# A change to a kernel

A Trainium2 kernel in raw Bass. Each change is traced through the code before it is run; then its result is given, and at the end why.

## The inputs

From the reference program:

~~~python
D_MODEL = 1024
BATCH = 1
SEQ = 256
DEPTH = 1
CHUNK = 64
D_CONV = D_MODEL
CONV_WIDTH = 31
D_SGU = D_MODEL
SGU_BLOCK = 128
SGU_GROUPS = 8
SGU_GROUP_DIM = D_SGU // SGU_GROUPS
D_IN = 2 * D_CONV + 2 * D_SGU + 2 * D_MODEL
SPLITS = (D_CONV, 2 * D_CONV, 2 * D_CONV + 2 * D_SGU, 2 * D_CONV + 2 * D_SGU + D_MODEL)
N_EXPERTS = 32
TOP_K = 4
D_EXPERT = D_MODEL
SWIGLU_LIMIT = 7.0
SWIGLU_ALPHA = 1.702
MOE_BLOCK = 128
LN_EPS = 1e-5
DEEPNORM_ALPHA = float((2 * DEPTH) ** 0.25)
DEEPNORM_BETA = float((8 * DEPTH) ** -0.25)
DEPTH_2 = 2
N_MIXERS = 2
N_POOL_LAYERS = (DEPTH_2 + 1) // 2
N_GDN_LAYERS = DEPTH_2 // 2
PLE_DIM = 256
D_FF = 4 * D_MODEL
POOL_WINDOWS = (2, 4, 8, 16)
N_POOL_GROUPS = len(POOL_WINDOWS)
POOL_GROUP = D_MODEL // N_POOL_GROUPS
GDN_HEADS = 8
GDN_HEAD_DIM = 128
GDN_KEY_DIM = GDN_HEADS * GDN_HEAD_DIM
GDN_VAL_DIM = GDN_HEADS * GDN_HEAD_DIM
GDN_CONV_DIM = 2 * GDN_KEY_DIM + GDN_VAL_DIM
CONV_WIDTH_2 = 4
RMS_EPS = 1e-6
L2_EPS = 1e-6
def setup_inputs(seed=0):
    out = dict(first_inputs(seed))
    for name, value in second_inputs(seed + 1).items():
        if name != "x":
            out[name + "_2"] = value
    return out
def setup_inputs(seed=0):
    import zlib
    import numpy as np
    out = dict(_drawn_inputs(seed))
    spreads = {}
    factors = {'b_mod': 4.473,
     'b_in': 8.0,
     'conv_b': 8.0,
     'ln_a_g': 8.0,
     'ln_a_b': 33.121,
     'b_a': 23.851,
     'ln_v_g': 8.0,
     'ln_v_b': 38.342,
     'b_s': 7.676,
     'b_b': 25.721,
     'b_out': 8.0,
     'b_router': 22.125,
     'b_gu': 8.0,
     'b_dn': 8.0,
     'post2_b': 3.048,
     'pool_b_2': 4.198,
     'gdn_norm_w_2': 25.824,
     'ple_gate_b_2': 8.0}
    for name, (base, spread) in spreads.items():
        noise = np.random.default_rng([zlib.crc32(name.encode()), seed]).standard_normal(out[name].shape)
        drawn = base * np.exp(spread * noise) if base else spread * noise
        out[name] = __import__('jax').numpy.asarray(drawn.astype(out[name].dtype))
    for name, factor in factors.items():
        out[name] = (out[name] * factor).astype(out[name].dtype)
    return out
~~~

## The kernel

This version passes the check below. Parts that the changes do not touch are left out, as marked.

~~~python
from contextlib import ExitStack
import concourse.bass as bass
from concourse import mybir
F32 = mybir.dt.float32
F32R = mybir.dt.float32r
BF16 = mybir.dt.bfloat16
I32 = mybir.dt.int32
ALU = mybir.AluOpType
ACT = mybir.ActivationFunctionType
AX = mybir.AxisListType
P = 128
BANKS = 8
BANK = 512
UK = 4
RING = 10
RING2 = 4
SPLITS = 3
# ... lines 18 to 24 stand in the diff
            "act_T0", "act_T1")
ACT_MAIN = ACT_OVER = ("sigmoid", "spread_T", "down")
def build(nc, A, out):
    S, D = A["x"].shape[1], A["x"].shape[2]
    NT = S // P
    ND = D // P
    NH = D // BANK
    TAPS = A["conv_w"].shape[1]
    PADC = TAPS - 1
    NE = A["w_router"].shape[2]
    NG = A["w_s"].shape[1]
    TOPK = 4
    EPS = 1e-5
    ALPHA1 = 2.0 ** 0.25
    ALPHA2 = 4.0 ** 0.25
    LIMIT, SWIGLU = 7.0, 1.702
    WINDOWS = (2, 4, 8, 16)
    HEADS = A["gdn_a_log_2"].shape[1]
    DFF = A["mlp_w1_2"].shape[2]
    GTAPS = A["gdn_conv_2"].shape[1]
    NBLK = S // BLK
    assert NT == 2 and D == 1024 and HEADS == ND and NG == ND and NE == 32
    ctx = ExitStack()
    with ctx:
        def sb(name, shape, dt=F32):
            return ctx.enter_context(nc.sbuf_tensor(name, shape, dt))
        def sem(name):
            return ctx.enter_context(nc.semaphore(name))
        ring_base = -(-nc.sbuf_base // 32) * 32
        ring = sb("ring", [P, RING, UK, BANK])
        ring_r = nc.alloc_sbuf_tensor_at("ring_r", [P, RING, UK, BANK], F32R, offset=ring_base)
        area_base = -(-nc.sbuf_base // 32) * 32
        area = sb("area", [P, 11 * 2048])
# ... lines 58 to 61 left out
        g2_bc = sb("g2_bc", [P, D])
# ... lines 63 to 66 left out
        before = sb("before", [P, P])
# ... lines 68 to 71 left out
        slot_row = sb("slot_row", [P, NBLK, 2, BLK])
        slot_int = g2_bc[:, 0:NBLK * 2 * BLK].bitcast(I32)
        inv_pos = sb("inv_pos", [P, 16])
        expert_hot = sb("expert_hot", [96, NE + 1], BF16)
        expert_sel = sb("expert_sel", [96, BLK], BF16)
# ... lines 77 to 83 left out
        w_router = sb("w_router_sb", [P, ND, NE])
        router_bc = sb("router_bc", [P, NE])
        rt = sb("rt", [P, 10, NT, NE])
        top8 = sb("top8", [P, NT, 8])
        rsum = sb("rsum", [P, NT])
        counts = sb("counts", [1, NE], I32)
        gateT = sb("gateT", [NE, S])
        place = sb("place", [P, NT, NE + 3])
        gate_of = sb("gate_of", [P, NT, NE])
# ... lines 93 to 98 left out
        def a(i, w=1):
            return area[:, i * 2048:(i + w) * 2048]
# ... lines 101 to 104 left out
        def half(i, j):
            return area[:, i * 2048 + j * 1024:i * 2048 + (j + 1) * 1024].rearrange("p (h d) -> p h d", d=P)
# ... lines 107 to 127 left out
        add("a_gate", slabs(w_in, range(C, 2 * C)))
        add("a_val", slabs(w_in, range(0, C)))
        add("v", slabs(w_in, range(3 * C, 4 * C)))
        mod2_halves = fours(w_mod, (4, 8))
        for i, (name, c) in enumerate((("u", 2 * C), ("u", 2 * C + 1), ("g_a", 4 * C), ("g_a", 4 * C + 1))):
            add(f"mod2_{i}", mod2_halves[4 * i:4 * i + 4])
            add(f"{name}_{c % C}", slabs(w_in, (c,)))
        add("g_b", slabs(w_in, range(5 * C, 6 * C)))
        add("w_b", slabs(A["w_b"][0], range(C)))
        add("w_a", slabs(A["w_a"][0], range(C)))
        add("w_out", slabs(A["w_out"][0], range(C)))
        PRE = len(stream)
        assert PRE % RING == 0
        for i in range(2):
            if i == 1:
                add("qkv", slabs(gdn_in, range(0, 3 * C)))
                add("z", slabs(gdn_in, range(3 * C, 4 * C)))
                add("gdn_out", slabs(gdn_out, range(C)))
            add(f"gate{i}", slabs(A["ple_gate_w_2"][i], range(C)))
            add(f"w1_{i}", slabs(A["mlp_w1_2"][i], range(DFF // BANK)))
            add(f"w2_{i}", [unit(A["mlp_w2_2"][i], kq, c) for kq in range(DFF // (UK * P)) for c in range(C)])
        first_unit = {}
        for n, (name, _) in enumerate(stream):
# ... lines 151 to 163 stand in the diff
            return ring_r[:, RING2 + 2 * (i % SPLITS) + 1, :, :]
        assert RING2 + 2 * SPLITS == RING
        def split_unit(eng, i, part):
            raw = ring[:, i % RING2, :, :]
            if part == "high":
                eng.wait_ge(w_full[i % RING2], landed_count(PRE + i))
                eng.wait_ge(w_used, PRE + NU * NE + max(i - SPLITS + 1, 0))
                nc.scalar.activation(unit_high(i), raw, ACT.Copy).then_inc(w_high, 1)
            else:
                eng.wait_ge(w_high, i + 1)
                nc.vector.tensor_tensor(unit_low(i), raw, unit_high(i), ALU.subtract).then_inc(w_split, 1)
        class Splitter:
            def __init__(self, eng, part):
                self.eng, self.part, self.next = eng, part, 0
            def below(self, end):
                for i in range(self.next, min(end, len(stream) - PRE)):
                    split_unit(self.eng, i, self.part)
                self.next = max(self.next, end)
        first_group, total = {}, [0]
        def group(name, n, align=None):
            while align is not None and total[0] % BANKS != align:
                total[0] += 1
            first_group[name] = total[0]
            total[0] += n
        for name, n in (("cols", 1), ("wsT", 2), ("mod1", 1), ("mod1T", 1), ("hT", 4), ("a_gate", 4), ("a_val", 4), ("v", 4),
                        ("mod2", 2), ("u", 4), ("g_a", 4), ("g_b", 4), ("mod2T", 2), ("convT", 4), ("mix", 4),
                        ("w_b", 4), ("yaT", 4), ("w_a", 4), ("w_out", 4), ("y_tok", 4), ("h2T", 4),
                        ("router", 1), ("h2_tok", 4), ("g2_bc", 2), ("pos", 1), ("gateT", 1)):
# ... lines 192 to 233 left out
        def G(name, i=0):
            return first_group[name] + i
# ... lines 236 to 239 left out
        for name, g0 in first_group.items():
            order.append((name, g0))
        names = [n for n, _ in order]
        sizes = {}
        for j, (name, g0) in enumerate(order):
            nxt = order[j + 1][1] if j + 1 < len(order) else total[0]
            sizes[name] = nxt - g0
        sizes["gateT"] = 1
        for name in names:
            for g in range(first_group[name], first_group[name] + sizes[name]):
                at[g % BANKS] += 1
                used[g] = at[g % BANKS]
        bank_full = [sem(f"bank_full{i}") for i in range(BANKS)]
        bank_free = [sem(f"bank_free{i}") for i in range(BANKS)]
        def claim(pe, g):
            if used[g] > 1:
                pe.wait_ge(bank_free[g % BANKS], used[g] - 1)
        def full(eng, g):
            eng.wait_ge(bank_full[g % BANKS], used[g])
        def emptied(eng, g):
            eng.wait_ge(bank_free[g % BANKS], used[g])
        def fills(ins, g):
# ... lines 262 to 268 stand in the diff
        alpha_done = sem("alpha_done")
        hid_high = sem("hid_high")
        root_asked, root_given = sem("root_asked"), sem("root_given")
        x_in = sem("x_in")
        packs_in = sem("packs_in")
        ws_in = sem("ws_in")
        rows_in = sem("rows_in")
        bc_in = sem("bc_in")
        bc_used = sem("bc_used")
        late_in = sem("late_in")
        consts = sem("consts")
        pool_step = sem("pool_step")
        dve_step = sem("dve_step")
        act_step = sem("act_step")
        conv_step = sem("conv_step")
        cond_ready = sem("cond_ready")
        wsT_ready = sem("wsT_ready")
        mod1_ready = sem("mod1_ready")
        hid_ready = sem("hid_ready")
        mod2_ready = sem("mod2_ready")
        xn_ready = sem("xn_ready")
        conv_ready = sem("conv_ready")
# ... lines 291 to 295 left out
        moe_pe, moe_dve, moe_act = sem("moe_pe"), sem("moe_dve"), sem("moe_act")
# ... lines 297 to 314 left out
        packs = area[:, 10 * 2048:10 * 2048 + 5 * P].rearrange("p (k n) -> p k n", n=P)
        PACK_ROWS = (128, 3 * ND, 96, 128, TAPS * ND - 128)
        b_s_row = area[0:1, 10 * 2048 + 1024:11 * 2048]
        ws_raw, wsT = half(9, 0), half(9, 1)
        mod_row = area[:, 8 * 2048 + 1024:9 * 2048].rearrange("p (r n) -> p r n", n=BANK)
        row8 = area[0:1, 8 * 2048:8 * 2048 + D]
        def col(name, i):
            return cols[:, COL[name] + i:COL[name] + i + 1]
        def rows(v):
            return v.rearrange("(r n) -> r n", n=P)
        window = apad[:, :, :].rearrange("p m t -> p (m t)")[:, 0:len(WINDOWS) * 3 * P]\
            .rearrange("p (g b t) -> p g b t", g=len(WINDOWS), b=3)
        pool_scale_bc, pool_b_row = a(7)[:, 0:D], a(7)[0:1, D:2 * D]
        H = {}
        for name, (i, j) in dict(qkT=(1, 0), kbg=(1, 1), kT=(6, 0), kbT=(6, 1), qT=(7, 0), DT=(7, 1), AT=(8, 0),
                                 X=(8, 1), XT=(9, 0), T=(9, 1), state=(10, 0), g_row=(10, 1)).items():
            H[name] = half(i, j)
        per_head = g2_bc[:, :].rearrange("p (h d) -> p h d", d=P)
        H["kb"], H["qdT"], H["wT"], H["M"], H["u"], H["o"] = H["qkT"], H["kT"], H["kbT"], H["kbT"], H["T"], H["DT"]
        w3, w6, w7 = a(3), a(6), a(7)
        h2_tok = tok(2)
        g2_diag = half(8, 0)
        xg = a(1).rearrange("p (b d s) -> p b d s", b=2, s=2 * BLK)
        g_min, g_sig, g_act = w3[:, 512:1024], w3[:, 1024:1536], w3[:, 1536:2048]
        u_clip, e_act = w6[:, 0:512], w6[:, 512:1024]
        actT = w6[:, 1024:1536].rearrange("p (j s) -> p j s", s=P)
        y_blk = w6[:, 1536:2048]
        spread = w7[:, 0:256].rearrange("p (t s) -> p t s", s=P)
# ... lines 343 to 352 stand in the diff
        bgu_tmp = a(4)[0:96, 0:512].bitcast(BF16)
        b_dn_sb = area[0:NE, 4 * 2048:4 * 2048 + D]
        R = {n: rt[:, i, :, :] for i, n in enumerate(
            ("logits", "above", "equal", "prefix", "tmp", "sel", "ex", "gates", "pos", "tmp2"))}
        s_ = {n: sm[:, i, :, :] for i, n in enumerate(
            ("b", "al", "abs", "sp", "gl", "beta", "g", "last", "eg", "kd", "ssq", "ssk", "sso", "ea", "t0"))}
        class Steps:
            def __init__(self, sem_, main, over, base):
                self.sem, self.base, self.over_len = sem_, base, len(over)
                self.per = len(main) + (NBLK - 1) * len(over)
                self.main = {n: (NBLK - 1) * len(over) + i + 1 for i, n in enumerate(main)}
                self.over = {n: i + 1 for i, n in enumerate(over)}
            def did(self, eng, where, step):
                e, b = where
                base = self.base + e * self.per
                if isinstance(b, int):
                    eng.wait_ge(self.sem, base + self.main[step])
                else:
                    eng.wait_ge(self.sem, b * self.over_len + (base - self.over_len + self.over[step]))
            def started(self, eng, where):
                e, b = where
                base = self.base + e * self.per
                if isinstance(b, int):
                    eng.wait_ge(self.sem, base + (NBLK - 1) * self.over_len)
                else:
                    eng.wait_ge(self.sem, b * self.over_len + (base - self.over_len))
        PE = Steps(moe_pe, PE_MAIN, PE_OVER, 3)
        DV = Steps(moe_dve, DVE_MAIN, DVE_OVER, 2)
        AC = Steps(moe_act, ACT_MAIN, ACT_OVER, 1)
        def experts(eng, steps, overflow, last_block):
            for e in range(NE):
                n_tok = eng.value_load(counts[0:1, e:e + 1], min_val=0, max_val=S)
                with eng.Fori(1, NBLK) as b:
                    with eng.If(n_tok - b * BLK > 0):
                        overflow((e, b))
                    with eng.Else():
                        steps.started(eng, (e, b))
                        eng.sem_inc(steps.sem, steps.over_len)
                last_block((e, 0))
        block = ctx.enter_context(nc.Block())
        @block.sync
        def _(sp):
            def load(n):
                s = slot_of(n)
# ... lines 397 to 403 stand in the diff
            def expert_source(u, e):
                w = A["w_gu"] if u < NGU else A["w_dn"]
                w = w[0, e:e + 1, :, :]
                if u < NGU:
                    return w[:, P * u:P * (u + 1), :].rearrange("o p n -> p (o n)")
                v = DN_ORDER[u - NGU]
                return w[:, 2 * P * v:2 * P * (v + 1), :].rearrange("o (p k) n -> p (o k n)", k=2)
            for n in range(PRE):
# ... lines 412 to 424 stand in the diff
            sp.dma_start(out[0].rearrange("(t p) d -> p t d", p=P), x_tok).then_inc(out_done, 16)
            sp.wait_ge(out_done, 16)
        @block.gpsimd
        def _(pool):
            n = [0]
            def link(ins):
                n[0] += 1
                ins.then_inc(pool_step, 1)
                pool.wait_ge(pool_step, n[0])
            def masked(t, pattern, base, cm, op, fill):
                link(nc.gpsimd.affine_select(out=t, in_=t, compare_op=op, fill=fill, base=base,
                                             pattern=pattern, channel_multiplier=cm))
            link(nc.gpsimd.memset(ident[:, :], 0.0))
            masked(ident[:, :], [[-1, P]], 0, 1, ALU.not_equal, 1.0)
            link(nc.gpsimd.memset(ones[:, :], 1.0))
            link(nc.gpsimd.memset(minus_half[:, :], -0.5))
            nc.gpsimd.memset(apad[:, :, 0:PADC], 0.0).then_inc(consts, 1)
            roots = [0]
            def inverse_root(t):
                roots[0] += 1
                pool.wait_ge(root_asked, roots[0])
                nc.gpsimd.tensor_tensor(t, t, minus_half[:, 0:t.shape[1]], ALU.pow).then_inc(root_given, 1)
# ... lines 447 to 466 left out
            link(nc.gpsimd.iota(slot_int, pattern=[[BLK, NBLK], [0, 2], [1, BLK]], base=0,
                                channel_multiplier=0))
            link(nc.gpsimd.tensor_copy(slot_row[:, :, :, :].rearrange("p b r s -> p (b r s)"), slot_int))
            link(nc.gpsimd.iota(slot_int[:, 0:16], pattern=[[1, 16]], base=1, channel_multiplier=0))
            link(nc.gpsimd.tensor_copy(inv_pos[:, :], slot_int[:, 0:16]))
            link(nc.gpsimd.memset(expert_hot[:, :], 0.0))
            for r in range(3):
                masked(expert_hot[:, 0:NE], [[-1, NE]], -NE * r, 1, ALU.not_equal, 1.0)
# ... lines 475 to 499 left out
            load(*[(bgu_raw[NE * r:NE * (r + 1), :], A["b_gu"][0]) for r in range(3)],
# ... lines 501 to 531 left out
            def load_ffn(i):
                pool.wait_ge(x_ready, NT * (2 + 2 * i))
                load((tok(7), A["ple_proj_2"][i].rearrange("(k p) n -> p k n", p=P)),
                     (area[:, 8 * 2048:8 * 2048 + 512].rearrange("p (t c) -> p t c", t=NT),
                      A["p_2"][i, 0].rearrange("(t p) c -> p t c", p=P)),
                     (area[0:1, 8 * 2048 + 1024:9 * 2048], A["ple_gate_b_2"][i:i + 1, :]))
# ... lines 538 to 554 left out
        def _(pe):
            mm = nc.tensor.matmul
            owed = [False]
            def settle(ins):
                if owed[0]:
                    ins.then_inc(w_used, 1)
# ... lines 561 to 570 left out
            def unit_ready(n):
                pe.wait_ge(w_full[slot_of(n)], landed_count(n))
                return ring[:, slot_of(n), :, :]
            def feature_major(name, gname, xT, n_slab, first=0):
                n0 = first_unit[name]
                for s in range(n_slab):
                    u = [unit_ready(n0 + 2 * s), unit_ready(n0 + 2 * s + 1)]
                    for q in range(2):
                        g = G(gname, 2 * (first + s) + q)
                        claim(pe, g)
                        for m in range(2):
                            for k in range(ND):
# ... lines 583 to 586 left out
                                if q == 1 and m == 1 and k == UK - 1:
                                    ins.then_inc(w_used, 1)
                        fills(ins, g)
                    owed[0] = True
            def token_major(name, gname, lhs, n_slab, bias=None):
                n0 = first_unit[name]
                for s in range(n_slab):
                    u = [unit_ready(n0 + 2 * s), unit_ready(n0 + 2 * s + 1)]
                    for t in range(NT):
# ... lines 596 to 600 left out
                        for k in range(ND):
# ... lines 602 to 604 left out
                            if t == NT - 1 and k == UK - 1:
                                ins.then_inc(w_used, 1)
# ... lines 607 to 618 left out
            def feature_major_late(name, gname, xs, slab, gi):
                gs = [G(gname, gi), G(gname, gi + 1)]
                for h in range(2):
# ... lines 622 to 635 left out
                    if h == 0:
                        ins.then_inc(w_used, 1)
                    else:
                        owed[0] = True
            def token_major_late(name, gname, lhs, n_slab, bias=None):
                for s in range(n_slab):
                    for h in range(2):
# ... lines 643 to 656 left out
                        if h == 0:
                            ins.then_inc(w_used, 1)
# ... lines 659 to 698 left out
            def modulation_half(name, n0, r, kq):
# ... lines 700 to 703 left out
                for k in range(UK):
                    for j in range(4):
# ... lines 706 to 708 left out
                        if k == UK - 1 and not (kq == 1 and j == 3):
                            ins.then_inc(w_used, 1)
# ... lines 711 to 767 left out
            for t in range(NT):
                for k in range(ND):
                    ins = mm(bank(g)[:, t * NE:(t + 1) * NE], h2T[:, k, t * P:(t + 1) * P], w_router[:, k, :],
# ... lines 771 to 774 left out
            for q in range(2):
                g = G("g2_bc", q)
# ... lines 777 to 785 left out
            mm(bank(g)[:, 0:NE], before[:, :], sel[:, 0, :], start=True, stop=True)
            mm(bank(g)[:, NE:2 * NE], before[:, :], sel[:, 1, :], start=True, stop=False)
            mm(bank(g)[:, NE:2 * NE], ones[:, :], sel[:, 0, :], start=False, stop=True)
            mm(bank(g)[0:1, 2 * NE:3 * NE], ones[:, 0:1], sel[:, 0, :], start=True, stop=False)
            ins = mm(bank(g)[0:1, 2 * NE:3 * NE], ones[:, 0:1], sel[:, 1, :], start=False, stop=True)
            fills(ins, g)
            pe.wait_ge(route_ready, 3)
            transposed(G("gateT"), [(gate_of[:, t, 0:NE], t * P) for t in range(NT)])
            for q in range(4):
                emptied(pe, G("h2_tok", q))
            emptied(pe, G("pos"))
            bX, bG, bU, bT = banks[4], banks[5], banks[6], banks[7]
            def step(ins):
                ins.then_inc(moe_pe, 1)
            def gather_pair(bk, p, dh):
                for d in range(UK):
                    for t in range(NT):
                        ins = mm(bk[:, d * P:(d + 1) * P], h2_tok[:, t, (UK * dh + d) * P:(UK * dh + d + 1) * P],
                                 slots[:, p, t, :], start=t == 0, stop=t == NT - 1)
                step(ins)
            def gather(s_):
                for d in range(ND):
                    for t in range(NT):
# ... lines 809 to 833 stand in the diff
                    pairs = e_act[:, 2 * i * P:2 * (i + 1) * P].rearrange("p (f k) -> p k f", k=2)
                    ins = mm(bk[:, j * P:(j + 1) * P], pairs[:, j, :],
                             ident[:, :], is_transpose=True, start=True, stop=True)
                step(ins)
            def spread_transposed(w, src):
                DV.did(pe, w, "spread1")
                for t in range(NT):
                    ins = mm(bX[:, t * P:(t + 1) * P], src[:, t, :], ident[:, :], is_transpose=True,
                             start=True, stop=True)
                step(ins)
            def down(w, last):
                for n, v in enumerate(DN_ORDER):
# ... lines 846 to 858 stand in the diff
                        step(ins)
            def scatter(st, y, last=False):
                for t in range(NT):
                    for hf in range(2):
                        ins = mm(banks[2 * t + hf][:, :], st[hf * BLK:(hf + 1) * BLK, t * P:(t + 1) * P],
                                 y[hf * BLK:(hf + 1) * BLK, :], start=False, stop=last)
                        if last:
                            fills(ins, G("moe", 2 * t + hf))
                        if t == 0 and hf == 0:
                            first = ins
                if not last:
                    step(ins)
                return first
            pe.wait_ge(moe_dve, 1)
            assert all(G("g2_bc", q) % BANKS not in (4, 6) for q in range(2)) and G("gateT") % BANKS not in (4, 6)
            for dh in range(2):
                gather_pair((bX, bU)[dh], 0, dh)
            emptied(pe, G("gateT"))
            for q in range(2):
                emptied(pe, G("g2_bc", q))
            pe.wait_ge(route_ready, 4)
            pe.wait_ge(bgu_ready, 1)
            for i in range(4):
                t, hf = i // NH, i % NH
                ins = mm(banks[i][:, :], gateT[:, t * P:(t + 1) * P], b_dn_sb[:, hf * BANK:(hf + 1) * BANK],
                         start=True, stop=False)
# ... lines 885 to 903 stand in the diff
                DV.did(pe, w, "next_slots1")
                gather_pair(bX, (pair + 1) % 2, j)
                activation_T(w, 0, bG)
                activation_T(w, 1, bU)
                DV.did(pe, w, "next_tokens")
                spread_transposed(w, spread)
                down(w, True)
            experts(pe, PE, overflow, last_block)
            pe.wait_ge(moe_act, AC.base + NE * AC.per)
            scatter(spread_T, y_blk, last=True)
            pe.wait_ge(windows_ready, 1)
            for t in range(NT):
                pe.wait_ge(x_ready, t + 1)
                for gi in range(4):
                    g = G("pooled", gi)
                    if t == 0:
                        claim(pe, g)
                    for m in range(2):
                        o = bank(g)[:, m * S + t * P:m * S + (t + 1) * P]
                        fs = slice((2 * gi + m) * P, (2 * gi + m + 1) * P)
                        ins = mm(o, x_tok[:, t, fs], window[:, gi, t, :], start=True, stop=t == 0)
                        if t == 1:
# ... lines 926 to 943 left out
            def ffn(i):
                to_features(f"xT_{i}", x_tok, x_ready, NT * (1 + 2 * i))
                pe.wait_ge(late_in, 224 + 48 * i)
                pt = area[:, 8 * 2048:8 * 2048 + 512].rearrange("p (t c) -> p t c", t=NT)
# ... lines 948 to 951 left out
                gb = area[0:1, 8 * 2048 + 1024:9 * 2048]
                token_major_late(f"gate{i}", f"gate_{i}", x_parts, C, bias=gb)
                emptied(pe, G(f"pT_{i}"))
                pT = area[:, 8 * 2048 + 512:8 * 2048 + 1024].rearrange("p (m t) -> p m t", m=2)
# ... lines 956 to 970 left out
                for kq in range(KQ):
                    pe.wait_ge(hid_ready, 2 * (DFF // BANK * i + kq + 1))
                    for c in range(C):
                        u = late_unit(n0 + C * kq + c)
                        for t in range(NT):
# ... lines 976 to 984 left out
                            elif t == NT - 1:
                                ins.then_inc(w_used, 1)
# ... lines 987 to 1029 left out
            def product(l, r):
                return lambda bk, i, h: mm(bk[:, i * P:(i + 1) * P], l[:, h, :], r[:, h, :], start=True, stop=True)
            def tr(src):
                return lambda bk, i, h: mm(bk[:, i * P:(i + 1) * P], src(h), ident[:, :], is_transpose=True,
# ... lines 1034 to 1037 left out
            def rows_and_transposes(n):
# ... lines 1039 to 1044 left out
                heads(f"g_row.{n}", lambda bk, i, h: mm(bk[:, i * P:(i + 1) * P], per_head[:, h, :], upto[:, :],
# ... lines 1046 to 1048 left out
            for n in range(NT):
# ... lines 1050 to 1081 left out
                for c in range(2):
                    r = slice(c * KCH, (c + 1) * KCH)
                    first = 2 * n + c == 0
                    if not first:
                        dve_step_ready()
                        heads(f"wS.{n}.{c}", lambda bk, i, h: mm(
                            bk[r, i * P:(i + 1) * P], H["wT"][:, h, r], H["state"][:, h, :], start=True, stop=True))
                        both_emptied(f"wS.{n}.{c}")
                    def o_of(bk, i, h):
                        if not first:
                            mm(bk[r, i * P:(i + 1) * P], H["qdT"][:, h, r], H["state"][:, h, :],
                               start=True, stop=False)
                        return mm(bk[r, i * P:(i + 1) * P], H["qkT"][r, h, r], H["u"][r, h, :],
                                  start=first, stop=True)
                    if 2 * n + c < 3:
                        heads(f"S.{n}.{c}", lambda bk, i, h: mm(
                            bk[:, i * P:(i + 1) * P], kd[r, h, :], H["u"][r, h, :], start=True, stop=True))
# ... lines 1099 to 1109 left out
        def _(act):
# ... lines 1111 to 1136 left out
            load(router_bc[:, :], A["b_router"][0:1, :].to_broadcast([P, NE]), rows_in)
# ... lines 1138 to 1175 left out
            pairs("yaT", lambda m, ps: f(feat(2)[:, m, :], ps, ACT.Silu, bias=col("ln_a_b", m),
                                         scale=col("ln_a_g", m)))
            act.wait_ge(mod2_ready, 1)
            act.wait_ge(bgu_ready, 1)
            pairs("h2T", lambda m, ps: f(feat(1)[:, m, :], ps, ACT.Identity, bias=modc[:, 24 + m:25 + m],
                                         scale=sc2p[:, m:m + 1]))
            for hf in range(NH):
                for t in range(NT):
                    g = G("h2_tok", NT * hf + t)
                    full(act, g)
                    empties(f(h2_tok[:, t, hf * BANK:(hf + 1) * BANK], bank(g)[:, :], ACT.Copy), g)
            act.wait_ge(route_ready, 1)
            for t in range(NT):
                ins = f(R["ex"][:, t, :], R["tmp"][:, t, :], ACT.Exp)
            ins.then_inc(moe_act, 1)
            def act_block(w, st, y):
                DV.did(act, w, "gate_min")
                f(g_sig, g_min, ACT.Sigmoid, scale=SWIGLU).then_inc(moe_act, 1)
                PE.did(act, w, "spread_T")
                f(st, banks[4][:, 0:S], ACT.Copy).then_inc(moe_act, 1)
                if isinstance(w[1], int):
                    act.wait_ge(w_used, PRE + (w[0] + 1) * NU)
                else:
# ... lines 1199 to 1205 stand in the diff
                g = G("pooled", q)
                full(act, g)
                empties(f(feat(8)[:, 2 * q:2 * q + 2, :], bank(g)[:, :].rearrange("p (m t) -> p m t", m=2),
                          ACT.Copy), g)
            def copy_high(gname):
                for q in range(4):
                    g = G(gname, q)
                    full(act, g)
                    f(feat_r(X_HIGH)[:, 2 * q:2 * q + 2, :], bank(g)[:, :].rearrange("p (m t) -> p m t", m=2),
                      ACT.Copy).then_inc(x_high, 1)
            def ffn(i):
                w0 = LATE[f"gate{i}"]
                late.below(w0 + 2)
                copy_high(f"xT_{i}")
                g = G(f"pT_{i}")
                full(act, g)
                empties(f(area[:, 8 * 2048 + 512:8 * 2048 + 1024], bank(g)[:, :], ACT.Copy), g)
                for s in range(NH):
                    late.below(w0 + 2 * s + 4)
                    for t in range(NT):
                        g = G(f"gate_{i}", NT * s + t)
                        full(act, g)
                        empties(f(tok(6)[:, t, s * BANK:(s + 1) * BANK], bank(g)[:, :], ACT.Sigmoid), g)
                w0 = LATE[f"w1_{i}"]
                def square_high(q):
                    c = HID_HIGH[q // 4] * 2048 + q % 4 * BANK
                    emptied(act, G(f"w1_{i}", q))
                    f(area_r[:, c:c + BANK], area[:, HID * 2048 + q * BANK:HID * 2048 + (q + 1) * BANK],
                      ACT.Square).then_inc(hid_high, 1)
                NQ = 2 * DFF // BANK
                for q in range(NQ):
# ... lines 1237 to 1240 left out
                    empties(f(area[:, HID * 2048 + q * BANK:HID * 2048 + (q + 1) * BANK], bank(g)[:, :],
# ... lines 1242 to 1282 left out
            f(s_["sp"], s_["abs"], ACT.Ln, bias=1.0).then_inc(gdn_act, 1)
# ... lines 1284 to 1333 left out
        def _(dve):
# ... lines 1335 to 1457 left out
            def bias_thirds(r, hf):
                ps, cs = slice(NE * r, NE * (r + 1)), slice(hf * 1024, (hf + 1) * 1024)
# ... lines 1460 to 1515 left out
            def residual(gname, alpha, between=lambda hf: None):
                last = None
                for hf in range(NH):
                    between(hf)
                    for t in range(NT):
# ... lines 1521 to 1524 left out
                        if last:
                            emptied(dve, last[0])
                            piece_stats(x_tok, *last[1:])
                        last = g, t, hf
                emptied(dve, last[0])
                piece_stats(x_tok, *last[1:])
# ... lines 1531 to 1540 left out
            link(v.memset(w7[:, :], 0.0))
# ... lines 1542 to 1545 left out
            def per_token(c):
                return c.to_broadcast([P, NT, NE])
            empties(v.tensor_tensor(L, bank(g)[:, 0:NT * NE].rearrange("p (t e) -> p t e", t=NT),
                                    router_bc[:, :].unsqueeze(1).to_broadcast([P, NT, NE]), ALU.add), g)
# ... lines 1550 to 1573 left out
            link(v.tensor_tensor(gate_of[:, :, 0:NE], R["gates"], per_token(rsum[:, :].unsqueeze(2)), ALU.mult))
# ... lines 1575 to 1577 left out
            link(v.tensor_copy(counts[:, :], bank(g)[0:1, 2 * NE:3 * NE]))
            empties(v.scalar_tensor_tensor(R["pos"], bank(g)[:, 0:2 * NE].rearrange("p (t e) -> p t e", t=NT), 1.0,
                                           R["sel"], ALU.add, ALU.mult), g)
            emptied(dve, g)
            link(v.tensor_scalar(place[:, :, 0:NE], R["pos"], -1.0, None, ALU.add))
# ... lines 1583 to 1589 left out
            def find_spread(dst, e, b):
                row = slot_row[:, 0, :, :] if isinstance(b, int) else \
                    slot_row[:, bass.ds(b, 1), :, :].rearrange("p o r s -> p (o r) s")
                for t in range(NT):
                    step(v.tensor_scalar(dst[:, t, :].rearrange("p (r s) -> p r s", r=2), row,
                                         place[:, t, e:e + 1], gate_of[:, t, e:e + 1],
                                         ALU.is_equal, ALU.mult))
            def copy_tokens(dst):
                step(v.tensor_copy(dst, banks[4][:, :].rearrange("p (d s) -> p d s", s=dst.shape[2])))
            def expert_row(e):
                step(v.tensor_copy(expert_sel[:, :], expert_hot[:, e:e + 1].to_broadcast([96, BLK])))
            def limited(w):
                PE.did(dve, w, "gate_up")
                step(v.tensor_scalar(g_min, banks[5][:, :], LIMIT, None, ALU.min))
                step(v.tensor_scalar(u_clip, banks[6][:, :], LIMIT, -LIMIT, ALU.min, ALU.max))
            def gated(w):
                AC.did(dve, w, "sigmoid")
                step(v.tensor_tensor(g_act, g_min, g_sig, ALU.mult))
                DV.did(dve, w, "gated")
# ... lines 1609 to 1611 left out
            def copy_act_T(w):
                for i, bk in enumerate((banks[5], banks[6])):
                    PE.did(dve, w, f"act_T{i}")
                    step(v.tensor_copy(actT[:, 2 * i:2 * i + 2, :],
                                       bk[:, 0:256].rearrange("p (j s) -> p j s", s=P)))
            for e in range(3):
                for t in range(NT):
                    n[0] += 1
                    v.tensor_scalar(slots[:, e // 2, t, e % 2 * BLK:(e % 2 + 1) * BLK], slot_row[:, 0, 0, :],
                                    place[:, t, e:e + 1], None, ALU.is_equal).then_inc(dve_step, 1)
            dve.wait_ge(dve_step, n[0])
            tick(moe_dve)
            g = G("gateT")
            full(dve, g)
            empties(v.tensor_copy(gateT[:, :], bank(g)[0:NE, 0:S]), g)
            emptied(dve, g)
            tick(route_ready)
            for q in range(2):
                g = G("g2_bc", q)
                full(dve, g)
                empties(v.tensor_copy(g2_bc[:, q * BANK:(q + 1) * BANK], bank(g)[:, :]), g)
            for dh in range(2):
                dve.wait_ge(moe_pe, 1 + dh)
                link(v.tensor_copy(xg[:, 0, UK * dh:UK * (dh + 1), :],
                                   banks[(4, 6)[dh]][:, :].rearrange("p (d s) -> p d s", s=2 * BLK)))
            link(v.tensor_copy(expert_sel[:, :], expert_hot[:, 0:1].to_broadcast([96, BLK])))
            tick(moe_dve)
            def overflow(w):
# ... lines 1640 to 1646 stand in the diff
                gated(w)
                copy_act_T(w)
            def last_block(w):
                e = w[0]
                pair, j = e // 2, e % 2
                PE.started(dve, w)
                find_slots(slots[:, (e + 3) // 2 % 2, :, (e + 3) % 2 * BLK:((e + 3) % 2 + 1) * BLK], e + 3, 0)
                find_spread(spread, e, 0)
                limited(w)
                gated(w)
                PE.did(dve, w, "next_gathered")
                copy_tokens(xg[:, (pair + 1) % 2, UK * j:UK * (j + 1), :])
                expert_row(e + 1)
                copy_act_T(w)
            experts(dve, DV, overflow, last_block)
            ytmp = tok(4)
            for t in range(NT):
                for hf in range(NH):
                    g = G("moe", 2 * t + hf)
                    full(dve, g)
                    cs = slice(hf * BANK, (hf + 1) * BANK)
                    empties(v.tensor_tensor(ytmp[:, t, cs], bank(g)[:, :], g2_bc[:, cs], ALU.mult), g)
                    emptied(dve, g)
# ... lines 1670 to 1681 left out
            def ffn(i):
# ... lines 1683 to 1699 left out
                for q in range(NQ):
                    if q < NQ - 4 and q % 2 == 0:
                        late.below(w0 + q + 4)
                    elif q >= NQ - 4 and q % 2 == 0:
# ... lines 1704 to 1708 left out
                    link(v.tensor_tensor(area[:, c], area[:, c], area[:, c], ALU.mult))
                    v.tensor_tensor(area_r[:, c], area[:, c], area_r[:, ch:ch + BANK], ALU.subtract)\
# ... lines 1711 to 1784 left out
            link(v.scalar_tensor_tensor(s_["sp"], s_["al"], 0.0, s_["sp"], ALU.max, ALU.add))
            link(v.scalar_tensor_tensor(s_["gl"], s_["sp"], -1.0,
# ... lines 1787 to 1938 left out
def kernel(**inputs):
# ... lines 1940 to 1944 left out
    for name, value in inputs.items():
        array = np.ascontiguousarray(value)
        arrays[f"in_{name}"] = array
        A[name] = nc.dram_tensor(f"in_{name}", array.shape, mybir.dt.from_np(array.dtype), kind="ExternalInput").ap()
# ... lines 1949 to 1952 left out
~~~

## The check

Each version is built for the chip and then run in the instruction-level simulator with its race detector on. The run must end, and the outputs must be finite and agree with the reference within bounds. A version can fail by a data race, a semaphore race, a deadlock, NaN or inf, wrong values, a read of memory that it has not written, or a refusal by the build. The simulator fills memory that was never written with NaN and refuses most reads of bytes that still belong to an earlier tile. The race detector takes semaphore waits and drains, with what follows from them, as order. Queue order serves between TensorE's matmuls and transposes, except in the row-tile case below; on another engine it does not order a compute instruction's write after an earlier compute instruction's read, whatever the distance. It also counts as data races, when nothing orders them, two engines on one PSUM bank and 32-partition quadrant, reads included; two matmuls from different row tiles of one tiling mode into one bank and quadrant; and two Pool instructions in which different Q7 cores both read or both write the same 16 partitions, the cores being counted from each operand's start partition. A wait on an engine's compute instruction covers its earlier compute instructions. Most reads of SBUF or PSUM bytes last written under another tensor's name are refused, padding included.

## Change 1, to the kernel above

~~~diff
--- before.py
+++ after.py
@@ -18,7 +18,7 @@
 KCH = 64
 BLK = 64
 PE_MAIN = ("gate_up", "scattered", "next_gathered", "act_T0", "act_T1", "spread_T")
-PE_OVER = ("gathered", "gate_up", "spread_T", "act_T0", "act_T1", "down", "scattered")
+PE_OVER = ("gathered", "gate_up", "scattered", "spread_T", "act_T0", "act_T1", "down")
 DVE_MAIN = ("next_slots0", "next_slots1", "spread0", "spread1", "gate_min", "up_clip", "gated", "act0", "act1",
             "next_tokens", "next_row", "act_T0", "act_T1")
 DVE_OVER = ("slots0", "slots1", "spread0", "spread1", "tokens", "gate_min", "up_clip", "gated", "act0", "act1",
@@ -151,13 +151,21 @@
             first_unit.setdefault(name, n)
         DN_ORDER = (0, 2, 1, 3)
         NGU, NU = ND, ND + len(DN_ORDER)
-        eslot = [ring[:, u, :, :].rearrange("p k n -> p (k n)") if u < RING else a(9 + u - RING)
-                 for u in range(NU)]
+        eslot = [ring[:, u, :, :].rearrange("p k n -> p (k n)") for u in range(RING)] + [a(9), a(10), a(5), a(8)]
+        ER = len(eslot)
+        def expert_slot(e, u):
+            return (NU * e + u) % ER
+        def expert_uses(s):
+            return len(range(s, NU * NE, ER))
+        def expert_landed(e, u):
+            return 16 * ((PRE // RING if expert_slot(e, u) < RING else 0) + (NU * e + u) // ER + 1)
         LATE = {name: n - PRE for name, n in first_unit.items() if n >= PRE}
         def slot_of(n):
             return n % RING if n < PRE else (n - PRE) % RING2
         def landed_count(n):
-            return 16 * (n // RING + 1) if n < PRE else 16 * (PRE // RING + NE + (n - PRE) // RING2 + 1)
+            if n < PRE:
+                return 16 * (n // RING + 1)
+            return 16 * (PRE // RING + expert_uses(slot_of(n)) + (n - PRE) // RING2 + 1)
         def unit_high(i):
             return ring_r[:, RING2 + 2 * (i % SPLITS), :, :]
         def unit_low(i):
@@ -262,7 +270,7 @@
             ins.then_inc(bank_full[g % BANKS], 1)
         def empties(ins, g):
             ins.then_inc(bank_free[g % BANKS], 1)
-        w_full = [sem(f"w_full{u}") for u in range(NU)]
+        w_full = [sem(f"w_full{u}") for u in range(ER)]
         w_used = sem("w_used")
         w_high, w_split = sem("w_high"), sem("w_split")
         x_high = sem("x_high")
@@ -343,10 +351,7 @@
         spread_T = w7[:, 256:512]
         slots = w3[:, 0:512].rearrange("p (b t s) -> p b t s", b=2, s=2 * BLK)
         xg_o = w7[:, 640:1152].rearrange("p (d s) -> p d s", s=BLK)
-        y_blk_o = w7[:, 1152:1664]
-        spread_T_o = w7[:, 1664:1920]
         slots_o = w7[:, 1920:2048].rearrange("p (t s) -> p t s", s=BLK)
-        spread_o = area[:, 5 * 2048:5 * 2048 + 256].rearrange("p (t s) -> p t s", s=P)
         bgu_raw = a(3)[0:96, :]
         bgu_res = a(1)[0:96, :]
         bgu_parts = a(4)[0:96, 1024:2048].bitcast(BF16)
@@ -397,7 +402,7 @@
                 if n >= PRE + RING2:
                     sp.wait_ge(w_split, n - PRE - RING2 + 1)
                 elif n >= PRE:
-                    sp.wait_ge(w_used, PRE + NU * (NE - 1) + (n - PRE) + 1)
+                    sp.wait_ge(w_used, PRE + ER * (expert_uses(s) - 1) + s + 1)
                 elif n >= RING:
                     sp.wait_ge(w_used, n - RING + 1)
                 sp.dma_start(ring[:, s, :, :], stream[n][1]).then_inc(w_full[s], 16)
@@ -412,13 +417,18 @@
                 load(n)
             for e in range(NE):
                 for u in range(NU):
-                    if e > 0:
-                        sp.wait_ge(w_used, PRE + (e - 1) * NU + u + 1)
-                    elif u < RING:
-                        sp.wait_ge(w_used, PRE - RING + u + 1)
-                    elif u == RING:
+                    n, s = NU * e + u, expert_slot(e, u)
+                    if n >= ER:
+                        sp.wait_ge(w_used, PRE + n - ER + 1)
+                    elif n < RING:
+                        sp.wait_ge(w_used, PRE - RING + n + 1)
+                    elif n == RING:
                         sp.wait_ge(areas_free, 1)
-                    sp.dma_start(eslot[u], expert_source(u, e)).then_inc(w_full[u], 16)
+                    elif n == RING + 2:
+                        sp.wait_ge(w_used, PRE)
+                    elif n == RING + 3:
+                        full(sp, G("g2_bc", 1))
+                    sp.dma_start(eslot[s], expert_source(u, e)).then_inc(w_full[s], 16)
             for n in range(PRE, len(stream)):
                 load(n)
             sp.wait_ge(x_ready, 5 * NT)
@@ -809,25 +819,28 @@
                         ins = mm(bX[:, d * BLK:(d + 1) * BLK], h2_tok[:, t, d * P:(d + 1) * P], s_[:, t, :],
                                  start=t == 0, stop=t == NT - 1)
                 step(ins)
-            def gate_and_up(w, x, last):
+            def gate_up_bias():
                 for part, bk in ((0, bG), (1, bU)):
                     for hf in range(2):
                         mm(bk[hf * BLK:(hf + 1) * BLK, :], expert_sel[:, :],
                            bgu_parts[:, (2 * part + hf) * BANK:(2 * part + hf + 1) * BANK],
                            start=True, stop=False)
+            def gate_and_up(w, x, last):
                 for kt in range(ND):
-                    weights(w, kt)
+                    block_u = weights(w, kt)
                     for part, bk in ((0, bG), (1, bU)):
                         for hf in range(2):
                             c = (2 * part + hf) * BANK
-                            ins = mm(bk[hf * BLK:(hf + 1) * BLK, :], x[:, kt, :], eslot[kt][:, c:c + BANK],
+                            ins = mm(bk[hf * BLK:(hf + 1) * BLK, :], x[:, kt, :], block_u[:, c:c + BANK],
                                      start=False, stop=kt == ND - 1)
                     if kt == ND - 1:
                         step(ins)
                     elif last:
                         ins.then_inc(w_used, 1)
             def weights(w, u):
-                pe.wait_ge(w_full[u], 16 * ((PRE // RING if u < RING else 0) + w[0] + 1))
+                s = expert_slot(w[0], u)
+                pe.wait_ge(w_full[s], expert_landed(w[0], u))
+                return eslot[s]
             def activation_T(w, i, bk):
                 DV.did(pe, w, f"act{i}")
                 for j in range(2):
@@ -846,13 +859,12 @@
                     fh, i = v // 2, v % 2
                     if n % 2 == 0:
                         DV.did(pe, w, f"act_T{i}")
-                    u = NGU + n
-                    weights(w, u)
+                    block_u = weights(w, NGU + n)
                     for k in range(2):
                         for hf in range(2):
                             c = k * D + hf * BANK
                             ins = mm(bT[hf * BLK:(hf + 1) * BLK, :], actT[:, 2 * i + k, fh * BLK:(fh + 1) * BLK],
-                                     eslot[u][:, c:c + BANK], start=n == 0 and k == 0, stop=n == 3 and k == 1)
+                                     block_u[:, c:c + BANK], start=n == 0 and k == 0, stop=n == 3 and k == 1)
                     if last:
                         ins.then_inc(w_used, 1)
                     elif n == 3:
@@ -885,19 +897,20 @@
             step(ins)
             def overflow(w):
                 DV.did(pe, w, "slots1")
-                AC.started(pe, w)
                 gather(slots_o)
+                gate_up_bias()
                 DV.did(pe, w, "tokens")
                 gate_and_up(w, xg_o, False)
-                spread_transposed(w, spread_o)
+                AC.started(pe, w)
+                scatter(spread_T, y_blk)
+                spread_transposed(w, spread)
                 activation_T(w, 0, bG)
                 activation_T(w, 1, bU)
                 down(w, False)
-                AC.did(pe, w, "down")
-                scatter(spread_T_o, y_blk_o)
             def last_block(w):
                 pair, j = w[0] // 2, w[0] % 2
                 DV.started(pe, w)
+                gate_up_bias()
                 gate_and_up(w, xg[:, pair % 2, :, j * BLK:(j + 1) * BLK], True)
                 AC.started(pe, w)
                 scatter(spread_T, y_blk).then_inc(w_used, 1)
@@ -1199,7 +1212,7 @@
                     PE.did(act, w, "down")
                 f(y, banks[7][:, :], ACT.Copy).then_inc(moe_act, 1)
             act.wait_ge(route_ready, 4)
-            experts(act, AC, lambda w: act_block(w, spread_T_o, y_blk_o), lambda w: act_block(w, spread_T, y_blk))
+            experts(act, AC, lambda w: act_block(w, spread_T, y_blk), lambda w: act_block(w, spread_T, y_blk))
             late = Splitter(act, "high")
             late.below(2)
             for q in range(4):
@@ -1640,7 +1653,7 @@
                 e, b = w
                 PE.started(dve, w)
                 find_slots(slots_o, e, b)
-                find_spread(spread_o, e, b)
+                find_spread(spread, e, b)
                 PE.did(dve, w, "gathered")
                 copy_tokens(xg_o)
                 limited(w)
~~~

### Trace

**Step 1. The hunks in order.**
- `PE_OVER`: "scattered" moves from last to third, still 7 names.
- `eslot`: 14 slots (ring 0..9, a(9), a(10), a(5), a(8)), with `expert_slot`, `expert_uses`, `expert_landed`, and a new `landed_count` for late units.
- `w_full`: 14 semaphores.
- Views `y_blk_o`, `spread_T_o` and `spread_o` are removed.
- SP `load`: new threshold on `w_used` for the first four late units.
- SP expert loop: waits by flat index n, with new gates for a(5) and a(8).
- PE: `gate_up_bias` is split out, and `weights` returns the slot.
- PE `down`: takes its weights from that slot.
- PE `overflow`: `AC.started` moves behind gather and gate_and_up, the scatter is deferred by one block, and `AC.did(pe, w, "down")` is removed.
- ACT: overflow blocks write `spread_T` and `y_blk`.
- DVE: overflow writes `spread`.

**Step 2. Slot arithmetic.** NU = 12, NE = 32, so 384 loads over ER = 14. 384 = 27*14 + 6, so slots 0..5 have 28 uses and slots 6..13 have 27.
- e=0, u=0: slot 0, awaited at 16*(PRE/10 + 1).
- e=1, u=2: n=14, slot 0, awaited at 16*(PRE/10 + 2); SP first waits `w_used` >= PRE+1.
- e=31, u=11: n=383, slot 5, 16*(PRE/10 + 28); SP waits PRE+370.

Unit 12e+11 needs PRE+12e-2 uses, which exist once expert e-1 is done. An overflow block of e, which frees nothing, therefore finds all 12 units. No cycle arises here.

**Step 3. Late units.** For s=0..3, `PRE + ER * (expert_uses(s) - 1) + s + 1` = PRE+379+s. The last user of slot s is n = 378+s, so this is exact. The landed count uses 28, as loaded. Slots 4..9, through `ring_r`, wait for PRE + 384 in `split_unit`.

**Step 4. Does each expert still give 12 `w_used` increments?** `gate_and_up` gives 7, the first scatter matmul 1, and `down` 4. The total is 12, in unit order.

**Step 5. New memory a(5) and a(8).** a(8) holds `g2_diag` in its first half. The load n=13 waits on `full(sp, G("g2_bc", 1))`, the fill after the matmuls that read it. The load n=12 into a(5) waits for all PRE units to be used. The earlier users of a(5) are in omitted lines, so only that much can be said. Printed later writers such as `load_ffn` and `feat(8)` wait for `x_ready` or "pooled", both after the last scatter. The g2_bc fill does not need an expert unit, so SP cannot deadlock there.

**Step 6. Step lists against code.** PE overflow now issues gather, gate_up, scatter, spread_T, act_T0, act_T1, down. That matches the new `PE_OVER`. `PE_MAIN` still matches `last_block`. The Else branch still adds 7 after `started`.

**Step 7. Deferred scatter.** Does ACT overwrite `spread_T` before PE has scattered the previous block? ACT waits `PE.did(act, w, "spread_T")`, and that step follows "scattered" in both lists. `y_blk` is written after "down" or the last `w_used`, later still. Does PE scatter too soon? `AC.started` stands directly before the scatter. At e=0, b=1 it asks moe_act >= 1*3 + (1-3) = 1, the Exp increment. The first scatter then reads initial `spread_T` and `y_blk`; w7 is memset to 0, and the clearing of `y_blk` is not printed, but the old `last_block` of e=0 read the same bytes at its own first scatter. Skipped blocks leave the pending pair for `last_block`. The accumulation is sound.

**Step 8. Shared `spread`.** DVE rewrites w7[0:256] in `find_spread` after `PE.started`, which covers the spread_T step of the previous block. Closed.

**Step 9. Early bias matmuls.** `gate_up_bias` writes banks 5 and 6 in overflow after DVE "slots1". The last readers of those banks are the DVE `copy_act_T` copies, earlier on DVE, and a wait on an engine's compute instruction covers its earlier compute instructions. `last_block` has `DV.started`. `expert_sel` is rewritten only after "next_gathered". Closed.

**Step 10. Bank 7.** `down` overwrites bT, which ACT read for the previous `y`. `AC.started` precedes it in both blocks. Closed.

**Step 11. Bank 4.** `gather(slots_o)` writes bX = banks[4]. ACT reads the same bank: `f(st, banks[4][:, 0:S], ACT.Copy)`, after PE's spread_T step of the previous block. The old overflow had `AC.started(pe, w)` before the gather. Now only `DV.did(pe, w, "slots1")` stands there. Does that imply ACT's copy?

DVE's chain to slots1 of block k+1 is `PE.started`, then `find_slots`. Its last ACT wait is `AC.did(dve, w, "sigmoid")` of block k. ACT's order is sigmoid, then spread_T copy, then down copy, so the sigmoid precedes the copy in question. `PE.started` proves that PE's transpose ended, which is when ACT may start reading.

PE's own path after spread_T of k is act_T and `down`, with waits on DVE and on `w_full`. SP's loads wait on `w_used`, a PE count. None leads through ACT's copy. `find_slots` itself is omitted, but its arguments are a destination, e and b, and the main block passes e+3, so it does not carry the current block's position.

**Step 12. Numbers.** With e=1, b=1 after main block 0: ACT has per = 3+9 = 12, so copy "spread_T" of main 0 brings moe_act to 1+9+2 = 12. The old wait asked 3 + (1+12-3) = 13. The new code asks for no value of moe_act before the gather. The same hole stands between overflow b=1 and b=2. Main blocks are safe, because their `gather_pair(bX, ...)` follows `AC.started`.

**Step 13. Does an overflow block run?** It needs an expert with more than 64 of 256 tokens. The mean is 256*4/32 = 32, and `b_router` is scaled by 22.125, which skews routing. Popular experts above 64 are likely, though counts cannot be formed from the page.

**Step 14. Weighing.** The gather writes bank 4 on all 128 partitions while ACT's read is unordered with it. The Trainium skill's PSUM page says a TensorE write and a ScalarE read on one bank and quadrant collide, without arbitration by the hardware. The detector judges by waits, so the missing order counts even where timing is kind. Slot arithmetic, step lists and the deferred scatter all hold. The forecast is a data race on PSUM bank 4 at an overflow block's gather; the remaining doubt is whether overflow runs.

Verdict before the run: it fails with a data race (chance of passing: 13 in 100).

### Result

The version failed with a data race.

~~~text
PsumBankConflict: PSUM bank conflict (core 0): PE WRITE(bank4) and the earlier Activation READ(bank4) both use PSUM bank 4, partitions 0-31, and nothing orders them: the earlier instruction is Activation instruction #97 and engine PE is only synchronized with Activation instructions through #96.
Prior Instruction I-14746 : ACT Activation wait:S[moe_pe]>=57 out=[dt.float32@area_set+14592:[[22528, 128], [1, 256]]] in=[dt.float32@bank4_set:[[512, 128], [1, 256]], 0, 1, 0] func=ActivationFunctionType.Copy  update:S[moe_act]++1
Current Instruction I-2903 :  PE Matmult wait:S[moe_dve]>=R[PE_tmp_2900] out=[dt.float32@bank4_set:[[512, 128], [1, 64]]] in=[dt.float32@area_set+16256:[[22528, 128], [1, 64]], dt.float32@area_set+4096:[[22528, 128], [1, 128]]] start_tensor_calc=True stop_tensor_calc=False tile_size=(128, 128) tile_position=(0, 0) 
~~~

## Trying a fix

Steps 11 and 12 found it. ACT #97, `wait:S[moe_pe]>=57`, is main block 1's copy out of bank4; PE's I-2903 is expert 2's overflow `gather`, ordered through #96. PE needs moe_act >= 24 first; a wait closing each block supplies it without awaiting the `y_blk` copy.

~~~diff
--- before.py
+++ after.py
@@ -908,4 +908,5 @@
                 activation_T(w, 1, bU)
                 down(w, False)
+                AC.did(pe, w, "spread_T")
             def last_block(w):
                 pair, j = w[0] // 2, w[0] % 2
@@ -922,4 +923,5 @@
                 spread_transposed(w, spread)
                 down(w, True)
+                AC.did(pe, w, "spread_T")
             experts(pe, PE, overflow, last_block)
             pe.wait_ge(moe_act, AC.base + NE * AC.per)
~~~

Every later gather now follows the preceding block's ACT copy out of bank 4, from a main block or an overflow block. That copy needs only work PE has already issued, so no cycle arises, and ACT's uncounted later increments follow the counted one. `AC.started` still guards `y_blk` and bank 7 at the deferred scatter. The remaining risk is a fault after expert 2 that the stop hid, such as a late reuse of a(5) in left-out lines. Chance of passing: 88 in 100.

The patched version passed the check.

The run confirms the missing order and its cure by a real wait; the patched version was not run on a chip. It adds more order than needed: where the next block is a `last_block`, its `gate_and_up` now also waits for the copy, an overlap given up. No run tested either wait alone. "only work PE has already issued" is false: `DV.did(act, w, "gate_min")` makes ACT need DVE's work too. No cycle follows from that, because PE's `down` has by then waited for `act_T1`, a later DVE step of the same block.

## Why change 1 failed

Two engines on one PSUM bank and quadrant must be ordered, reads included, as the check and the Trainium skill's PSUM page have it. Before the change, `AC.started(pe, w)` in front of `gather(slots_o)` supplied that order. By that page a chip raises `PSUM_COLLISION`, with wrong read data, if the two overlap; overlap is possible, not certain (not run).

The trace in hindsight. The forecast was right, and step 11 decided it. Recounted against the code, 28 and 27 uses, PRE+379+s, PRE+370, twelve `w_used` increments, `moe_act` 12 and the old wait 13 all agree. One sentence of step 11 is inexact: it puts `act_T` after `spread_T` on PE, which holds for an overflow block, but `last_block`, the case in the message, does both transposes before `spread_T`, and only `down` follows. The conclusion stands, since nothing there waits on ACT's copy. The result settles step 13's doubt: an overflow block does run. Steps 5, 7, 11 and 13 touched omitted lines or a guess about routing; the printed lines carried the verdict. Step 12's second case, between overflow b = 1 and b = 2, was not shown failing, and the wait that closes `overflow` in the patched version covers it. No second fault showed.

To carry over. When a wait on another engine is moved later past other work, list what the crossed instructions touch: each PSUM bank and quadrant, and the SBUF bytes that either engine writes. For each, find the other engine's last earlier access, read or write, and a remaining chain of waits that reaches that very access, not only an earlier step of the same block.
